# A change to a kernel

A Trainium2 kernel in raw Bass. Each change is traced through the code before it is run; then its result is given, and at the end why.

## The inputs

From the reference program:

~~~python
D_MODEL = 1024
BATCH = 1
SEQ = 512
DEPTH = 2
N_MIXERS = 3
POOL_WINDOWS = (2, 4, 8, 16)
POOL_GROUPS = len(POOL_WINDOWS)
POOL_GROUP_DIM = D_MODEL // POOL_GROUPS
SGU_CHUNK = 128
SGU_WIDTH = D_MODEL
SGU_HEAD_DIM = 128
SGU_HEADS = SGU_WIDTH // SGU_HEAD_DIM
MLA_HEADS = 16
MLA_Q_LORA = 256
MLA_KV_LORA = 128
MLA_NOPE = 128
MLA_ROPE = 64
MLA_V = 128
ROPE_THETA = 10000.0
Q_BLOCK = 128
D_FF = 4 * D_MODEL
RMS_EPS = 1e-6
LN_EPS = 1e-5
MAX_POS_OFFSET = 4096
N_POOL_LAYERS = len(range(0, DEPTH, N_MIXERS))
N_SGU_LAYERS = len(range(1, DEPTH, N_MIXERS))
N_MLA_LAYERS = len(range(2, DEPTH, N_MIXERS))
DEPTH_2 = 1
HEAD_DIM = 64
D_ATTN = D_MODEL // 2
D_RWKV = D_MODEL - D_ATTN
N_Q_HEADS = D_ATTN // HEAD_DIM
N_KV_HEADS = max(1, N_Q_HEADS // 4)
Q_PER_KV = N_Q_HEADS // N_KV_HEADS
D_KV = N_KV_HEADS * HEAD_DIM
WINDOW = 128
BLOCK = 128
N_BUCKETS = 32
MAX_DISTANCE = 128
N_RWKV_HEADS = D_RWKV // HEAD_DIM
LORA_DECAY = 64
LORA_ICLR = 64
LORA_GATE = 128
def setup_inputs(seed=0):
    out = dict(first_inputs(seed))
    for name, value in second_inputs(seed + 1).items():
        if name != "x":
            out[name + "_2"] = value
    return out
def setup_inputs(seed=0):
    import zlib
    import numpy as np
    out = dict(_drawn_inputs(seed))
    spreads = {}
    factors = {'sgu_ln_g': 2.818,
     'sgu_ln_b': 8.0,
     'norm_mix_post_2': 3.461,
     'norm_ffn_pre_2': 3.413,
     'norm_ffn_post_2': 4.987,
     'sinks_2': 8.0,
     'ln_x_g_2': 4.145,
     'ln_x_b_2': 4.465,
     'conv_b_2': 3.446}
    for name, (base, spread) in spreads.items():
        noise = np.random.default_rng([zlib.crc32(name.encode()), seed]).standard_normal(out[name].shape)
        drawn = base * np.exp(spread * noise) if base else spread * noise
        out[name] = __import__('jax').numpy.asarray(drawn.astype(out[name].dtype))
    for name, factor in factors.items():
        out[name] = (out[name] * factor).astype(out[name].dtype)
    return out
~~~

## The kernel

This version passes the check below. Parts that the changes do not touch are left out, as marked.

~~~python
import math
from contextlib import ExitStack
import numpy as np
import concourse.bass as bass
from concourse import mybir
F32 = mybir.dt.float32
FR = mybir.dt.float32r
ACT = mybir.ActivationFunctionType
ALU = mybir.AluOpType
AX = mybir.AxisListType.X
P = 128
D = 1024
DT = D // P
T = 512
DFF = 4096
POOL_WINDOWS = (2, 4, 8, 16)
RMS_EPS = 1e-6
# ... lines 18 to 26 left out
VEC_AT = {}
_at = 0
for _name, _rows in VECS:
    VEC_AT[_name] = _at
# ... lines 31 to 40 left out
def constants():
    r = np.arange(P)
    row, col = r[:, None], r[None, :]
# ... lines 44 to 70 left out
SLABS = {"mlp0": 0, "sgu_in": 32, "sgu_out": 40, "mlp1": 44, "proj": 76, "w_out": 86, "ffn": 90}
N_SLABS = 138
GROUPS = {"mlp0": 0, "sgu_in": 12, "sgu_out": 16, "mlp1": 18, "proj": 30, "w_out": 35, "ffn": 37}
PROJ_TILES = ((18, 19, 10, 11), (12, 13, 4, 5), (0, 1, 2, 3), (6, 7, 8, 9), (14, 15, 16, 17))
UNITS = 8
LOOKED_AHEAD = 1
def emptied_by():
# ... lines 78 to 84 stand in the diff
        table.append([])
        for e in tiles:
# ... lines 87 to 101 left out
WIDE = wide_uses()
WIDE_AT = {use: x for x, use in enumerate(WIDE)}
WIDE_EMPTIER = {"values": "act", "scores": "dve", "pair_b": "dve", "pair_k": "dve", "rows": "act", "probs": "act",
                "gate": "act", "bonus": "dve", "attn": "act"}
WIDE_EMPTIED = [(WIDE_EMPTIER[name], sum(WIDE_EMPTIER[n] == WIDE_EMPTIER[name] for n, _ in WIDE[:x + 1]))
                for x, (name, _) in enumerate(WIDE)]
ADA_RING = 4
# ... lines 109 to 119 stand in the diff
    "act": ("silu_made", "table_made", "bs_copied", "v_rooted", "second_rooted", "scale_copied", "first_copied", "decay_copied", "rates_copied", "keys_squared",
            "key_norms_rooted", "o_squared", "o_rooted"),
# ... lines 122 to 136 left out
class Tally:
    def __init__(self, sem):
        self.sem, self.n = sem, 0
    def on(self, ins):
        ins.then_inc(self.sem, 1)
        self.n += 1
        return self.n
class Places:
    def __init__(self, nc):
        def keep(name, shape, dt=F32):
            return nc.alloc_sbuf_tensor(name, shape, dt)
        self.xT = keep("xT", [P, DT, T])
# ... lines 149 to 152 left out
        self.gain = keep("gain", [P, 48])
        self.rstd_diag = keep("rstd_diag", [P, 4, P])
        self.rstd_rows = keep("rstd_rows", [P, 4])
        self.scale_rows = keep("scale_rows", [P, 2, 4])
        self.tmp = keep("tmp", [P, 2, T])
        self.sink = keep("sink", [P, 8])
        self.c_act = keep("c_act", [P, DT])
# ... lines 160 to 165 stand in the diff
            def place(name, shape, dt=F32):
                return stack.enter_context(nc.sbuf_tensor(name, shape, dt, side=side) if side
                                           else nc.sbuf_tensor(name, shape, dt))
            return stack, place
        def rings(n):
            stack, place = stage(self)
# ... lines 172 to 175 left out
        s, place = stage(self)
# ... lines 177 to 187 left out
        early, place = stage(self)
        self.h_hi = place("h_hi", [P, DT, T], FR)
        self.h_lo = place("h_lo", [P, DT, T], FR)
        s, place = stage(self)
# ... lines 192 to 197 left out
        s, place = stage(self)
# ... lines 199 to 210 left out
        s, place = stage(self)
# ... lines 212 to 215 left out
        s, place = stage(self)
        self.lora = place("lora", [P, T])
        self.scale = place("scale", [P, T])
        s.close()
        mixer, place = stage(self, "right")
        self.ar = place("ar", [P, 4, 2, T])
        self.kkT = place("kkT", [P, 4, T])
        self.vvT = place("vvT", [P, 4, T])
        self.bT = place("bT", [P, 4, T])
        self.gT = place("gT", [P, 4, T])
        self.bonus = place("bonus", [P, 4, T])
# ... lines 227 to 233 left out
        s, place_s = stage(self, "right")
# ... lines 235 to 239 left out
        self.bias = place_brief("bias", [P, 8, 256])
# ... lines 241 to 243 left out
        late, place = stage(self)
        self.attnT = place("attnT", [P, 4, T])
        self.o_rows = place("o_rows", [P, 4, 8, 64])
        s, place_s = stage(self)
# ... lines 248 to 270 left out
        m_parts, place = stage(self)
        self.m_hi = place("m_hi", [P, DT, T], FR)
        self.m_lo = place("m_lo", [P, DT, T], FR)
        s, place_s = stage(self)
        self.o_sq = place_s("o_sq", [P, 4, 8, 64])
        self.gs = place_s("gs", [P, 2, 4, 8])
# ... lines 277 to 283 stand in the diff
        late.close()
        mixer.close()
        ring = rings(2)
        s, place = stage(self)
        self.f_hi = place("f_hi", [P, DT, T], FR)
# ... lines 289 to 305 stand in the diff
        return hi[:, s % 2], lo[:, s % 2]
    def block(self, u):
# ... lines 308 to 311 left out
    def col(self, name, k):
        return self.vec[:, VEC_AT[name] + k:VEC_AT[name] + k + 1]
    def modv(self, layer, part, k):
        a = 54 * layer + 8 * part + k
        return self.mod[:, a:a + 1]
# ... lines 317 to 324 stand in the diff
    if norm in ADDED_ON_POOL:
        return "pool_added", 7 * ADDED_ON_POOL.index(norm) + k
    return "dve_added", sum(additions(n) for n in ADDED_ON_DVE[:ADDED_ON_DVE.index(norm)]) + k
def slab_sources(t):
    def block(w, k, cols):
        return w[512 * k:512 * k + 512, cols].rearrange("(k p) n -> p k n", p=P)
    def linear(w, kslabs, groups, k0=0):
# ... lines 332 to 336 left out
    def ffn():
        up, down = t["w_ffn_up_2"], t["w_ffn_down_2"]
        out = []
        for half in range(2):
# ... lines 341 to 377 left out
def sync_program(sy, t, out, m, sem):
    sy.dma_start(m.const[:, 0:P], t["const"][:, 0:P]).then_inc(sem("ident_in"), 16)
    sy.dma_start(m.vec_rows[:, :, :], t["vecs"].rearrange("(j p) n -> p j n", p=P)).then_inc(sem("vec_in"), 16)
# ... lines 381 to 390 left out
    for s, parts in enumerate(slab_sources(t)):
        if s == SLABS["w_out"]:
            blocks_in(sy, t, m, sem)
        if s >= 2:
            sy.wait_ge(sem("hi_made"), s - 1)
            sy.wait_ge(sem("lo_made"), s - 1)
        if len(parts) == 1:
            (cols, src), = parts
            for k in (0, 2):
                sy.dma_start(m.raw[:, s % 2, k:k + 2, cols], src[:, k:k + 2]).then_inc(sem(f"raw_in{s % 2}"), 16)
        else:
            for cols, src in parts:
                sy.dma_start(m.raw[:, s % 2, :, cols], src).then_inc(sem(f"raw_in{s % 2}"), 16)
        if s == SLABS["w_out"]:
# ... lines 405 to 415 stand in the diff
        engine, count = EMPTIED[group][n]
        te.wait_ge(sem(f"{engine}_emptied"), count)
    def slab(s, group, hi, lo, first, last, before_k=None, before_n=None, weights_stationary=True, k_outer=False, after_n=None):
# ... lines 419 to 421 left out
        order = [(n, k) for k in range(4) for n in range(4)] if k_outer else [(n, k) for n in range(4) for k in range(4)]
# ... lines 423 to 441 left out
    def norm_mean(norm, squares):
        name, count = added(norm, additions(norm))
        te.wait_ge(sem(name), count)
        apart = norm in LAST_APART
        for j in range(4):
            mm = te.matmul(bank[:, 4, j:j + 1], squares[:, 3, P * j:P * j + P], m.mean_ones[:, 0:1], start=j == 0, stop=not apart,
                           skip_group_check=True)
        if apart:
            te.wait_ge(sem("squared"), 8 * norm + 8)
# ... lines 451 to 463 stand in the diff
        te.matmul(m.rstd_bank, ones[:, :], m.rstd_diag[:, :, :].rearrange("p j t -> p (j t)"),
                  start=True, stop=True).then_inc(sem("spread"), 1)
    def normed(norm, k):
        te.wait_ge(sem("normed_hi"), 8 * NORMED[norm] + k + 1)
        te.wait_ge(sem("normed_lo"), 8 * NORMED[norm] + k + 1)
# ... lines 469 to 471 left out
        mm = te.transpose(bank[:, 7, P * j:P * j + P], m.vec_rows[:, j], ident)
# ... lines 473 to 524 left out
                te.wait_ge(sem("x_mixed"), 2 * g - 1 + n)
# ... lines 526 to 538 left out
    def mlp(layer, norm, next_norm, u_hi, u_lo, sq, beside=None):
        s0, g0 = SLABS[f"mlp{layer}"], GROUPS[f"mlp{layer}"]
        norm_spread(norm)
        for half in range(2):
            for g in range(4):
                group, s = g0 + 6 * half + g, s0 + 16 * half + 2 * g
                for k in range(2):
                    def before_n(n):
# ... lines 547 to 549 left out
                            te.wait_ge(sem("x_mixed"), 8)
                    def before_k(kk):
# ... lines 552 to 554 left out
            for g in range(2):
                group, s = g0 + 6 * half + 4 + g, s0 + 16 * half + 8 + 4 * g
                for k in range(4):
                    def before_n(n):
                        emptied(group - 1, n)
                    def before_k(kk):
# ... lines 561 to 585 left out
    def two_slabs(name, g, hi, lo, before_k=None, weights_stationary=True, k_outer=False, beside=None):
        group, s = GROUPS[name] + g, SLABS[name] + 2 * g
        for k in range(2):
            def before_n(n):
# ... lines 590 to 681 left out
    def blocks(part):
# ... lines 683 to 686 left out
        for j in (2 * part, 2 * part + 1):
            tok = slice(P * j, P * j + P)
# ... lines 689 to 695 left out
    for place in range(5):
        group, s = GROUPS["proj"] + place, SLABS["proj"] + 2 * place
        for k in range(2):
            def before_n(n):
                emptied(group - 1, n)
            def before_k(kk):
# ... lines 702 to 723 left out
        n, half = divmod(it, 2)
# ... lines 725 to 731 left out
        mm.then_inc(sem("wide_full"), 1)
# ... lines 733 to 738 left out
        mm.then_inc(sem("wide_full"), 1)
    def values(it):
        n, half = divmod(it, 2)
        te.wait_ge(sem("wide_emptied_act"), WIDE_EMPTIED[WIDE_AT["probs", it]][1])
# ... lines 743 to 754 left out
        mm.then_inc(sem("wide_full"), 1)
    def pair(name, u, stationary):
        j, i0, slot = m.block(u)
        tok = slice(P * j, P * j + P)
# ... lines 759 to 762 left out
        mm.then_inc(sem("wide_full"), 1)
    def rows(u):
        j, i0, slot = m.block(u)
        tok = slice(P * j, P * j + P)
        b = wide("rows", u)
        te.wait_ge(sem("kend_made"), u + 1)
# ... lines 769 to 773 left out
        mm.then_inc(sem("wide_full"), 1)
    def key_values(u):
        slot = m.block(u)[2]
        te.wait_ge(sem("wide_emptied_dve"), WIDE_EMPTIED[WIDE_AT["pair_k", u]][1])
        te.wait_ge(sem("wide_emptied_act"), WIDE_EMPTIED[WIDE_AT["rows", u]][1])
# ... lines 779 to 789 left out
            te.wait_ge(sem("pt_made"), u)
# ... lines 791 to 852 left out
        te.wait_ge(sem("pt_made"), u + 1)
        before = 2 * u if c else 2 * (u - 2) + 1
# ... lines 855 to 874 left out
        mm.then_inc(sem("wide_full"), 1)
# ... lines 876 to 880 left out
        mm.then_inc(sem("wide_full"), 1)
# ... lines 882 to 885 left out
        mm.then_inc(sem("wide_full"), 1)
# ... lines 887 to 896 left out
    for u in range(UNITS):
# ... lines 898 to 920 left out
        step(u, 0)
# ... lines 922 to 927 stand in the diff
            mm = te.transpose(bank[:, 4 + i, P * j:P * j + P], m.o_rows[:, j].rearrange("p h d -> p (h d)")[:, P * i:P * i + P], ident)
# ... lines 929 to 932 left out
    for g in range(2):
        group, s = GROUPS["w_out"] + g, SLABS["w_out"] + 2 * g
        for k in range(2):
            def before_n(n):
# ... lines 937 to 953 stand in the diff
            group, s = g0 + 10 * half + i, s0 + 24 * half + 2 * i
            for k in range(2):
# ... lines 956 to 962 stand in the diff
            group, s = g0 + 10 * half + 8 + g, s0 + 24 * half + 16 + 4 * g
            for k in range(4):
                def before_n(n):
                    emptied(group - 1, n)
                def before_k(kk):
# ... lines 968 to 983 stand in the diff
    def split_to(until):
        for s in range(made["slabs"], min(until + 1, N_SLABS)):
# ... lines 986 to 989 left out
            se.activation(m.ring(s)[0], m.raw[:, slot], ACT.Copy).then_inc(sem("hi_made"), 1)
            made["slabs"] = s + 1
    def emptied(group, n):
        engine, count = EMPTIED[group][n]
        se.wait_ge(sem(f"{engine}_emptied"), count)
    def full(last_slab, group, n):
        if n < 3:
            se.wait_ge(sem("tile_full"), 3 * group + n + 1)
# ... lines 998 to 1006 stand in the diff
        place = squares[:, (k - 1) % 3] if k else squares[:, 3]
        se.activation(place, src, ACT.Square).then_inc(sem("squared"), 1)
    def root(norm):
        se.wait_ge(sem("meaned"), norm + 1)
        se.activation(m.rstd_rows[:, :], bank[:, 4, 0:4], ACT.Sqrt, bias=m.eps[:, 0:1]).then_inc(sem("rooted"), 1)
    def normalise_hi(norm, hi, shift=None):
        for k in range(DT):
            se.wait_ge(sem("scaled"), 8 * NORMED[norm] + k + 1)
            if shift:
                ins = se.activation(hi[:, k], m.tmp[:, k % 2], ACT.Identity, bias=shift(k))
            else:
                ins = se.activation(hi[:, k], m.tmp[:, k % 2], ACT.Copy)
            ins.then_inc(sem("normed_hi"), 1)
# ... lines 1020 to 1042 left out
        se.activation(m.h[:, k, 16:], m.tmp[:, k % 2], ACT.Identity, bias=m.modv(0, 0, k)).then_inc(sem("h_made"), 1)
# ... lines 1044 to 1046 left out
    se.wait_ge(sem("x_mixed"), 8)
# ... lines 1048 to 1052 left out
        for half in range(2):
# ... lines 1054 to 1062 left out
                    se.activation(m.tmp[:, n % 2], bank[:, n], ACT.Relu).then_inc(sem("act_emptied"), 1)
# ... lines 1064 to 1092 left out
        place = m.tmp[:, (o - 1) % 2] if o else m.first_rstd
# ... lines 1094 to 1106 left out
        s, group = SLABS["sgu_in"] + 2 * g, GROUPS["sgu_in"] + g
# ... lines 1108 to 1120 left out
            se.activation(place, bank[:, n], ACT.Gelu).then_inc(sem("act_emptied"), 1)
# ... lines 1122 to 1176 left out
        s, group = SLABS["proj"] + 2 * place, GROUPS["proj"] + place
# ... lines 1178 to 1185 left out
                se.activation(dest[o], bank[:, n], ACT.Copy, scale=0.125 if o < 4 else 1.0).then_inc(sem("act_emptied"), 1)
# ... lines 1187 to 1202 left out
    se.wait_ge(sem("spread"), NORM_FINAL + 1)
# ... lines 1204 to 1222 left out
    def wide_full(name, u):
        x = WIDE_AT[name, u]
        se.wait_ge(sem("wide_full"), x + 1)
        return 2 * (x % 2)
    def exps(it, heads):
        n, half = divmod(it, 2)
# ... lines 1229 to 1231 left out
        for i in heads:
            ins = se.activation(m.scores[:, i, j0:], m.scores[:, i, j0:], ACT.Exp, bias=sm[:, 1, i:i + 1],
                                accum_out=sm[:, 3, i:i + 1])
# ... lines 1235 to 1241 left out
        se.activation(m.p_t[:, j0:].rearrange("p q i t -> p q (i t)"), bank[:, b + j0:b + 2], ACT.Copy).then_inc(sem("wide_emptied_act"), 1)
# ... lines 1243 to 1250 left out
                      flat[:, 768:1024].rearrange("p (i h d) -> p i h d", i=2, h=2), ACT.Copy).then_inc(sem("wide_emptied_act"), 1)
# ... lines 1252 to 1255 left out
    def out_copy(u):
# ... lines 1257 to 1259 left out
        to = m.o_rows[:, j, 2 * i0:2 * i0 + 4].rearrange("p (i h) d -> p h i d", h=2)
# ... lines 1261 to 1272 left out
    se.activation(m.v_rows[:, :, :], bank[:, b].rearrange("p (n d) -> p n d", n=4), ACT.Copy).then_inc(sem("wide_emptied_act"), 1)
# ... lines 1274 to 1276 left out
    for u in range(UNITS):
# ... lines 1278 to 1291 left out
        else:
            for part in range(2):
                b = wide_full("gate", part)
                se.activation(m.gT[:, 2 * part:2 * part + 2], bank[:, b:b + 2], ACT.Copy).then_inc(sem("wide_emptied_act"), 1)
        if u % 2:
            n = u // 2
# ... lines 1298 to 1333 stand in the diff
        for i in range(8):
            s, group = s0 + 2 * i, g0 + i
            split_to(s + 2)
            for n in range(4):
# ... lines 1338 to 1341 left out
                se.activation(m.conv[:, n], bank[:, n], ACT.Identity, scale=m.col("conv_w_2", 128 + place),
                              bias=m.col("conv_b_2", place)).then_inc(sem("conv_started"), 1)
            split_to(s + 3)
            for n in range(2):
                tile = 16 * half + 2 * i + n
                emptied(group, n)
                se.activation(m.conv[:, n], m.conv[:, n], ACT.Gelu_apprx_tanh).then_inc(sem("gate_made"), 1)
                se.wait_ge(sem("f_made"), tile + 1)
                se.activation(m.u3_hi[:, 2 * i + n], m.conv[:, n], ACT.Copy).then_inc(sem("f_hi_made"), 1)
        for g in range(2):
            s, group = s0 + 16 + 4 * g, g0 + 8 + g
            for k in range(4):
# ... lines 1354 to 1369 stand in the diff
def vector_program(ve, t, m, sem):
    bank, ident = m.bank, m.ident
    own = Tally(sem("dve_step"))
# ... lines 1373 to 1385 left out
    def emptied(group, n):
        engine, count = EMPTIED[group][n]
        ve.wait_ge(sem(f"{engine}_emptied"), count)
    def inverse_and_diagonal(norm):
        ve.wait_ge(sem("rooted"), norm + 1)
        n = own.on(ve.reciprocal(m.rstd_rows[:, :], m.rstd_rows[:, :]))
        ve.wait_ge(own.sem, n)
        ve.tensor_tensor(m.rstd_diag[:, :, :], ident.unsqueeze(1).broadcast_to([P, 4, P]),
                         m.rstd_rows[:, :].unsqueeze(2).broadcast_to([P, 4, P]), ALU.mult).then_inc(sem("diag_made"), 1)
    def add_square(norm, k, squares):
        before = 8 * norm + k + 1
        ve.wait_ge(sem("squared"), before)
        if k > 1:
            name, count = added(norm, k - 1)
            ve.wait_ge(sem(name), count)
        ve.tensor_tensor(squares[:, 3], squares[:, 3], squares[:, (k - 1) % 3], ALU.add).then_inc(sem("dve_added"), 1)
    def normalise_lo(norm, src, lo, hi, gain, shift=None):
        at = 8 * NORMED[norm]
        ve.wait_ge(sem("spread"), norm + 1)
        def scale(k):
            if k >= 2:
                ve.wait_ge(sem("normed_hi"), at + k - 1)
                ve.wait_ge(sem("normed_lo"), at + k - 1)
            ve.scalar_tensor_tensor(out=m.tmp[:, k % 2], in0=src[:, k], scalar=gain(k), in1=m.rstd_bank,
                                    op0=ALU.mult, op1=ALU.mult).then_inc(sem("scaled"), 1)
        scale(0)
        for k in range(DT):
            if k + 1 < DT:
                scale(k + 1)
            ve.wait_ge(sem("scaled"), at + k + 1)
            ve.wait_ge(sem("normed_hi"), at + k + 1)
            if shift:
                ins = ve.scalar_tensor_tensor(out=lo[:, k], in0=m.tmp[:, k % 2], scalar=shift(k), in1=hi[:, k].bitcast(F32),
                                              op0=ALU.add, op1=ALU.subtract)
            else:
                ins = ve.tensor_tensor(lo[:, k], m.tmp[:, k % 2], hi[:, k].bitcast(F32), ALU.subtract)
            ins.then_inc(sem("normed_lo"), 1)
# ... lines 1423 to 1447 left out
        return ve.scalar_tensor_tensor(out=m.gain[:, at:at + 8], in0=m.mod[:, scale_at:scale_at + 8], scalar=1.0,
                                       in1=m.vec[:, norm_at:norm_at + 8], op0=ALU.add, op1=ALU.mult)
# ... lines 1450 to 1462 left out
    ve.wait_ge(sem("spread"), 1)
    for k in range(DT):
        if k >= 2:
            ve.wait_ge(sem("h_made"), k - 1)
        ve.scalar_tensor_tensor(out=m.tmp[:, k % 2], in0=m.xT[:, k], scalar=m.gain[:, k:k + 1], in1=m.rstd_bank,
                                op0=ALU.mult, op1=ALU.mult).then_inc(sem("h_scaled"), 1)
# ... lines 1469 to 1476 left out
        ve.scalar_tensor_tensor(out=m.pooled[:, 2 * g:2 * g + 2], in0=source[:, :, 16:], scalar=1.0 / POOL_WINDOWS[g], in1=hg,
                                op0=ALU.mult, op1=ALU.subtract)
        inv_count = m.cst("pool_inv", 16 * g, 16).unsqueeze(1).broadcast_to([P, 2, 16])
        ve.wait_ge(sem("h_made"), 8)
# ... lines 1481 to 1488 left out
                                    op0=ALU.mult, op1=ALU.add).then_inc(sem("x_mixed"), 1)
# ... lines 1490 to 1520 left out
    def mlp(layer, norm, next_norm, gain, shift, u_hi, u_lo, sq, beside=None):
# ... lines 1522 to 1524 left out
        for half in range(2):
# ... lines 1526 to 1530 left out
                    ve.wait_ge(sem("act_emptied"), EMPTIED[g0 + 6 * half + g][n][1])
# ... lines 1532 to 1553 left out
                                            op0=ALU.mult, op1=ALU.add).then_inc(sem("dve_emptied"), 1)
# ... lines 1555 to 1564 left out
        ve.scalar_tensor_tensor(out=m.h_lo[:, o], in0=m.xT[:, o], scalar=m.gain[:, 40 + o:41 + o], in1=m.h_hi[:, o].bitcast(F32),
                                op0=ALU.mult, op1=ALU.subtract).then_inc(sem("gained_lo"), 1)
# ... lines 1567 to 1648 left out
        s, group = SLABS["sgu_out"] + 2 * g, GROUPS["sgu_out"] + g
# ... lines 1650 to 1658 left out
                                    op0=ALU.mult, op1=ALU.add).then_inc(sem("dve_emptied"), 1)
# ... lines 1660 to 1694 left out
                                        in1=dest[o][:, 1:], op0=ALU.mult, op1=ALU.add).then_inc(sem("dve_emptied"), 1)
# ... lines 1696 to 1718 left out
    def keys_decayed():
# ... lines 1720 to 1726 left out
        for i in range(4):
            ins = ve.tensor_tensor(kk4[:, i, :, 1:], kk4[:, i, :, 1:], cum4[:, i, :, 0:63], ALU.mult)
# ... lines 1729 to 1735 left out
    def r_decayed():
        for i in range(4):
            ve.wait_ge(sem("dve_emptied"), EMPTIED[GROUPS["proj"] + 3][i][1])
            ins = ve.tensor_tensor(m.rT[:, i], m.rT[:, i], m.cum[:, i], ALU.mult)
        ins.then_inc(sem("r_decayed"), 1)
    def inverses(high, low):
# ... lines 1742 to 1744 left out
        for r in range(high, low - 1, -1):
# ... lines 1746 to 1751 left out
            ins = ve.tensor_tensor(m.y[:, 0:r, r:32], m.y[:, 0:r, r:32], part, ALU.subtract)
# ... lines 1753 to 1759 left out
        ve.tensor_tensor(m.bT[:, n], bank[:, n], m.scale[:, :], ALU.mult).then_inc(sem("dve_emptied"), 1)
# ... lines 1761 to 1764 left out
        ve.scalar_tensor_tensor(out=dest[o][:, 1:], in0=m.bT[:, n, 0:T - 1], scalar=m.col("rwkv_shift_mix_2", o - 6),
                                in1=dest[o][:, 1:], op0=ALU.mult, op1=ALU.add).then_inc(sem("first_shifted"), 1)
# ... lines 1767 to 1827 left out
    def wide_full(name, u):
# ... lines 1829 to 1872 left out
    def unit_ends(u):
        j, i0, slot = m.block(u)
        tok = slice(P * j, P * j + P)
# ... lines 1876 to 1880 left out
        for c in range(2):
            b, at = ((4, 256), (5, 256))[c]
            ins = ve.tensor_tensor(m.pt[:, :, c], m.pdiag[:, :, c], bank[:, b, at:at + 128].rearrange("p (i k) -> p i k", i=2), ALU.add)
# ... lines 1884 to 1894 left out
    for u in range(UNITS):
# ... lines 1896 to 1912 left out
        if u + 2 == UNITS:
            ve.wait_ge(sem("blocks_in"), 128)
            for i in range(4):
                ins = ve.scalar_tensor_tensor(out=m.bonus[:, i], in0=m.rT[:, i], scalar=m.col("r_k_2", i), in1=m.kkT[:, i],
# ... lines 1917 to 1939 left out
    ve.wait_ge(sem("wide_emptied_act"), WIDE_EMPTIED[WIDE_AT["gate", 1]][1])
    n = own.on(ve.tensor_tensor(m.oT[:, :, :], m.oT[:, :, :], m.bonus[:, :, :], ALU.add))
    ve.wait_ge(own.sem, n)
    ve.tensor_tensor(m.oT[:, :, :], m.oT[:, :, :], m.gT[:, :, :], ALU.mult).then_inc(sem("o_gated"), 1)
    ve.wait_ge(sem("mix_hi"), 1)
    ve.tensor_tensor(m.m_lo[:, 0:4], m.attnT[:, :, :], m.m_hi[:, 0:4].bitcast(F32), ALU.subtract).then_inc(sem("mix_lo"), 1)
# ... lines 1946 to 1971 stand in the diff
        for i in range(8):
            s, group = s0 + 2 * i, g0 + i
# ... lines 1974 to 1983 left out
            for n in range(2):
# ... lines 1985 to 1987 left out
                ve.tensor_tensor(m.conv[:, n], m.conv[:, n], m.conv[:, 2 + n], ALU.mult).then_inc(sem("f_made"), 1)
                ve.wait_ge(sem("f_made"), tile + 1)
                ve.wait_ge(sem("f_hi_made"), tile + 1)
                ve.tensor_tensor(m.u3_lo[:, 2 * i + n], m.conv[:, n], m.u3_hi[:, 2 * i + n].bitcast(F32), ALU.subtract).then_inc(sem("f_lo_made"), 1)
        for g in range(2):
            s, group = s0 + 16 + 4 * g, g0 + 8 + g
# ... lines 1994 to 2017 stand in the diff
    ge.dma_start(m.sink[:, :], t["sinks_2"].broadcast_to([P, 8])).then_inc(sem("rel_in"), 16)
    ge.dma_start(m.pool_w[:, :, :, :].rearrange("p g k n -> p (g k) n"),
                 t["pool_w"][0].rearrange("g (k p) n -> p (g k) n", p=P)).then_inc(sem("pool_w_in"), 16)
    def add_square(norm, k, squares):
        ge.wait_ge(sem("squared"), 8 * norm + k + 1)
        if k > 1:
            name, count = added(norm, k - 1)
            ge.wait_ge(sem(name), count)
        ge.tensor_tensor(squares[:, 3], squares[:, 3], squares[:, (k - 1) % 3], ALU.add).then_inc(sem("pool_added"), 1)
# ... lines 2027 to 2079 left out
    def unit_scaled(u):
# ... lines 2081 to 2086 left out
        for q, src in enumerate((m.kkT, m.bT)):
            ins = ge.tensor_tensor(m.kend[:, q].rearrange("p i (c s) -> p i c s", c=2),
                                   src[:, i0:i0 + 2, P * j:P * j + P].rearrange("p i (c s) -> p i c s", c=2),
                                   pc.unsqueeze(3).broadcast_to([P, 2, 2, 64]), ALU.mult)
        ins.then_inc(sem("kend_made"), 1)
        if u:
            ge.wait_ge(sem("pt_made"), u)
        ge.tensor_tensor(m.pdiag[:, :, :, :], m.cst("ident64").unsqueeze(1).unsqueeze(1).broadcast_to([P, 2, 2, 64]),
                         pc.unsqueeze(3).broadcast_to([P, 2, 2, 64]), ALU.mult).then_inc(sem("pdiag_made"), 1)
    ge.wait_ge(sem("slab_used"), SLABS["w_out"])
# ... lines 2097 to 2102 stand in the diff
    scalar_program(nc.scalar, t, m, sem)
    vector_program(nc.vector, t, m, sem)
# ... lines 2105 to 2111 left out
def laid_out(inputs):
# ... lines 2113 to 2117 left out
    w_in, w_out = arrays["w_in_2"].copy(), arrays["w_out_2"].copy()
# ... lines 2119 to 2142 left out
~~~

## The check

Each version is built for the chip and then run in the instruction-level simulator with its race detector on. The run must end, and the outputs must be finite and agree with the reference within bounds. A version can fail by a data race, a semaphore race, a deadlock, NaN or inf, wrong values, a read of memory that it has not written, or a refusal by the build. The simulator fills memory that was never written with NaN and refuses most reads of bytes that still belong to an earlier tile.

## Change 1, to the kernel above

~~~diff
--- before.py
+++ after.py
@@ -78,7 +78,7 @@
     mlp = (["act"] * 4 + ["dve"] * 2) * 2
     groups = [[e] * 4 for e in mlp + ["act"] * 4 + ["dve"] * 2 + mlp]
     groups += [["act" if o < 6 else "dve" for o in tiles] for tiles in PROJ_TILES]
-    groups += [["act"] * 4] * 2 + [["dve"] * 4] * 20
+    groups += [["dve"] * 4] * 22
     count = {"act": 0, "dve": 0}
     table = []
     for tiles in groups:
@@ -109,11 +109,11 @@
 ADA_ON_DVE = (0, 2, 3, 5, 6, 7, 9, 10, 11)
 ADA_ON_PE = (1, 4, 8)
 ADA1_LOADS = 24
-NORM_MIX0, NORM_MLP0, NORM_MIX1, NORM_MLP1, NORM_FINAL, NORM_POST, NORM_FFN, NORM_LAST = range(8)
+NORM_MIX0, NORM_MLP0, NORM_MIX1, NORM_MLP1, NORM_FINAL = range(5)
 ADDED_ON_POOL = (NORM_MIX0,)
-ADDED_ON_DVE = (NORM_MLP0, NORM_MIX1, NORM_MLP1, NORM_FINAL, NORM_POST, NORM_LAST)
+ADDED_ON_DVE = (NORM_MLP0, NORM_MIX1, NORM_MLP1, NORM_FINAL)
 NORM_PROJ = "proj"
-NORMED = {NORM_MLP0: 0, NORM_MIX1: 1, NORM_MLP1: 2, NORM_PROJ: 3, NORM_FFN: 4}
+NORMED = {NORM_MLP0: 0, NORM_MIX1: 1, NORM_MLP1: 2, NORM_PROJ: 3}
 MILESTONES = {
     "pe": ("vec_turned", "looked_up", "ws_turned", "bs_spread", "ws_summed", "second_meaned", "scale_spread", "decay_full", "rates_full",
             "key_norms_full", "key_norms_turned"),
@@ -160,6 +160,7 @@
         self.mean_ones = keep("mean_ones", [P, P])
         self.ones = keep("ones", [P, P])
         self.eps = keep("eps", [P, 3])
+        self.row_ms = keep("row_ms", [P, 5, 4])
         self.bank = nc.alloc_psum_tensor("bank", [P, 8, 512], F32)
         def stage(to, side=None):
             stack = ExitStack()
@@ -277,7 +278,7 @@
         self.oT = place_s("oT", [P, 4, T])
         s.close()
         s, place_s = stage(self)
-        self.mixed = place_s("mixed", [P, DT, T])
+        self.mixed = place_s("mixed", [P, 4, D])
         s.close()
         m_parts.close()
         ring.close()
@@ -289,17 +290,17 @@
         self.f_lo = place("f_lo", [P, DT, T], FR)
         self.u3_hi = place("u3_hi", [P, 16, T], FR)
         self.u3_lo = place("u3_lo", [P, 16, T], FR)
-        self.f = place("f", [P, DT, T])
+        self.f = place("f", [P, 4, D])
         self.conv = place("conv", [P, 4, T])
-        s.close()
-        s, place = stage(self)
-        self.sq_f = place("sq_f", [P, DT, T])
-        self.rows_out = place("rows_out", [P, 4, D])
+        self.last_g = place("last_g", [P, D])
         s.close()
         self.ident = self.cst("ident")
         self.rstd_bank = self.bank[:, 5]
         self.rT = self.ar[:, :, 1]
         self.kk = self.ar[:, :, 0]
+        self.x_before = self.ar[:, :, :, :].rearrange("p i a t -> p i (a t)")
+        self.x_rows2 = self.xT[:, :, :].rearrange("p (n k) t -> p n (k t)", n=4)
+        self.post_g, self.pre_g = (self.bT[:, 2 * q:2 * q + 2].rearrange("p i t -> p (i t)") for q in range(2))
         self.first_rstd = self.rstd_diag[:, :, :].rearrange("p j t -> p (j t)")
     def ring(self, s):
         hi, lo = self.rings[0 if s < SLABS["w_out"] else 1 if s < SLABS["ffn"] else 2]
@@ -317,8 +318,7 @@
     def ada_slot(self, g):
         n = g % ADA_RING
         return self.ada_ring[:, n] if n < ADA_RING - 1 else self.x_rows[:, :, :].rearrange("p j (a n) -> p (j a) n", a=2)
-LAST_APART = (NORM_MIX1, NORM_MLP1, NORM_POST, NORM_LAST)
-SUMMED_ON_PE = (NORM_FFN,)
+LAST_APART = (NORM_MIX1, NORM_MLP1)
 def additions(norm):
     return 6 if norm in LAST_APART else 7
 def added(norm, k):
@@ -405,11 +405,10 @@
             bias_in(sy, t, m, sem)
         elif s == SLABS["w_out"] + 1:
             inverses_in(sy, t, m, sem)
-    for half in range(2):
-        cols = slice(512 * half, 512 * half + 512)
-        sy.wait_ge(sem("rows_turned_out"), 4 * half + 4)
-        sy.dma_start(out[0].rearrange("(j p) n -> p j n", p=P)[:, :, cols], m.rows_out[:, :, cols]).then_inc(sem("stored"), 16)
-    sy.wait_ge(sem("stored"), 32)
+    for n in range(4):
+        sy.wait_ge(sem("x_finished"), n + 1)
+        sy.dma_start(out[0, P * n:P * n + P], m.f[:, n]).then_inc(sem("stored"), 16)
+    sy.wait_ge(sem("stored"), 64)
 def tensor_program(te, t, m, sem):
     bank, ident, ones = m.bank, m.ident, m.ones
     def emptied(group, n):
@@ -451,13 +450,6 @@
             for j in range(4):
                 mm = te.matmul(bank[:, 4, j:j + 1], squares[:, 0, P * j:P * j + P], m.mean_ones[:, 0:1], start=False, stop=True,
                                skip_group_check=True)
-        mm.then_inc(sem("meaned"), 1)
-    def norm_mean_of_all(norm, squares):
-        for k in range(DT):
-            te.wait_ge(sem("squared"), 8 * norm + k + 1)
-            for j in range(4):
-                mm = te.matmul(bank[:, 4, j:j + 1], squares[:, k, P * j:P * j + P], m.mean_ones[:, 0:1], start=k == 0 and j == 0,
-                               stop=k == DT - 1, skip_group_check=True)
         mm.then_inc(sem("meaned"), 1)
     def norm_spread(norm):
         te.wait_ge(sem("diag_made"), norm + 1)
@@ -922,6 +914,18 @@
         if u % 2:
             attn_back(u // 2)
     step(UNITS - 1, 1)
+    def x_to_rows(j):
+        if j >= 2:
+            te.wait_ge(sem("x_rowed"), j - 1)
+        else:
+            te.wait_ge(sem("wide_emptied_act"), WIDE_EMPTIED[WIDE_AT["attn", 3]][1])
+            te.wait_ge(sem("wide_emptied_dve"), WIDE_EMPTIED[WIDE_AT["bonus", 1]][1])
+        te.wait_ge(sem("x_final"), DT)
+        for k in range(DT):
+            mm = te.transpose(bank[:, 2 * (j % 2) + k // 4, P * (k % 4):P * (k % 4) + P], m.xT[:, k, P * j:P * j + P], ident)
+        mm.then_inc(sem("x_to_rows"), 1)
+    for j in range(4):
+        x_to_rows(j)
     te.wait_ge(sem("o_scaled"), MILESTONE["o_scaled"])
     for i in range(4):
         for j in range(4):
@@ -937,17 +941,19 @@
                 if g:
                     emptied(group - 1, n)
                 else:
-                    te.wait_ge(sem("wide_emptied_act"), WIDE_EMPTIED[WIDE_AT["attn", 3]][1])
-                    te.wait_ge(sem("wide_emptied_dve"), WIDE_EMPTIED[WIDE_AT["bonus", 1]][1])
+                    te.wait_ge(sem("x_rowed"), 3 + n // 2)
             def before_k(kk):
                 mix_ready(4 * k + kk)
             slab(s + k, group, m.m_hi[:, 4 * k:4 * k + 4], m.m_lo[:, 4 * k:4 * k + 4], k == 0, k == 1,
-                 before_k if g == 0 else None, before_n, k_outer=g == 0 and k == 0)
-    squares = m.ar[:, :, :, :].rearrange("p i a t -> p (i a) t")
-    norm_mean(NORM_POST, squares)
-    norm_spread(NORM_POST)
-    norm_mean_of_all(NORM_FFN, squares)
-    norm_spread(NORM_FFN)
+                 before_k if g == 0 else None, before_n, weights_stationary=False, k_outer=g == 0 and k == 0)
+    for n in range(4):
+        te.wait_ge(sem("rows_normed"), n + 1)
+        if n >= 2:
+            te.wait_ge(sem("f_in_lo"), n - 1)
+        b = 4 + 2 * (n % 2)
+        for k in range(DT):
+            mm = te.transpose(bank[:, b + k // 4, P * (k % 4):P * (k % 4) + P], m.mixed[:, n, P * k:P * k + P], ident)
+        mm.then_inc(sem("h_turned"), 1)
     s0, g0 = SLABS["ffn"], GROUPS["ffn"]
     for half in range(2):
         for i in range(8):
@@ -956,7 +962,9 @@
                 def before_n(n):
                     emptied(group - 1, n)
                 def before_k(kk):
-                    normed(NORM_FFN, 4 * k + kk)
+                    if k == 0 and kk == 0:
+                        te.wait_ge(sem("f_in_hi"), 4)
+                        te.wait_ge(sem("f_in_lo"), 4)
                 slab(s + k, group, m.f_hi[:, 4 * k:4 * k + 4], m.f_lo[:, 4 * k:4 * k + 4], k == 0, k == 1,
                      before_k if half == 0 and i == 0 else None, before_n)
         for g in range(2):
@@ -968,16 +976,7 @@
                     te.wait_ge(sem("f_hi_made"), 16 * half + 4 * k + kk + 1)
                     te.wait_ge(sem("f_lo_made"), 16 * half + 4 * k + kk + 1)
                 slab(s + k, group, m.u3_hi[:, 4 * k:4 * k + 4], m.u3_lo[:, 4 * k:4 * k + 4], k == 0, k == 3,
-                     before_k if g == 0 else None, before_n, k_outer=g == 0 and k == 0)
-    norm_mean(NORM_LAST, m.conv)
-    norm_spread(NORM_LAST)
-    for k in range(DT):
-        te.wait_ge(sem("x_finished"), k + 1)
-        if k >= 2:
-            te.wait_ge(sem("rows_turned_out"), k - 1)
-        for j in range(4):
-            mm = te.transpose(bank[:, 6 + k % 2, P * j:P * j + P], m.xT[:, k, P * j:P * j + P], ident)
-        mm.then_inc(sem("x_turned_back"), 1)
+                     before_k if g == 0 else None, before_n, weights_stationary=False, k_outer=g == 0 and k == 0)
 def scalar_program(se, t, m, sem):
     bank = m.bank
     made = {"slabs": 0}
@@ -998,9 +997,6 @@
         else:
             se.wait_ge(sem("slab_used"), last_slab + 1)
     def square(norm, k, src, squares):
-        if norm in SUMMED_ON_PE:
-            se.activation(squares[:, k], src, ACT.Square).then_inc(sem("squared"), 1)
-            return
         if k >= 4:
             name, count = added(norm, k - 3)
             se.wait_ge(sem(name), count)
@@ -1298,36 +1294,59 @@
             b = wide_full("attn", n)
             se.activation(m.attnT[:, :, P * n:P * n + P], bank[:, b].rearrange("p (i t) -> p i t", i=4), ACT.Copy).then_inc(sem("wide_emptied_act"), 1)
     out_copy(UNITS - 1)
+    def x_rowed(j):
+        if j == 0:
+            se.wait_ge(sem("pt_made"), UNITS)
+        se.wait_ge(sem("x_to_rows"), j + 1)
+        b = 2 * (j % 2)
+        se.activation(m.x_before[:, j], bank[:, b:b + 2].rearrange("p b t -> p (b t)"), ACT.Copy).then_inc(sem("x_rowed"), 1)
+    x_rowed(0)
+    x_rowed(1)
     se.wait_ge(sem("o_centred"), MILESTONE["o_centred"])
     o32, q32 = (a[:, :, :, :].rearrange("p j h d -> p (j h) d") for a in (m.o_rows, m.o_sq))
     se.activation(q32, o32, ACT.Square).then_inc(sem("o_squared"), 1)
+    x_rowed(2)
+    x_rowed(3)
     var = m.gs[:, 1].rearrange("p j h -> p (j h)")
     se.wait_ge(sem("o_varied"), MILESTONE["o_varied"])
     se.activation(var, var, ACT.Sqrt, scale=1.0 / 64, bias=m.eps[:, 2:3]).then_inc(sem("o_rooted"), 1)
     se.activation(m.m_hi[:, 0:4], m.attnT[:, :, :], ACT.Copy).then_inc(sem("mix_hi"), 1)
     se.wait_ge(sem("o_gated"), MILESTONE["o_gated"])
     se.activation(m.m_hi[:, 4:8], m.oT[:, :, :], ACT.Copy).then_inc(sem("mix_hi"), 1)
-    squares = m.ar[:, :, :, :].rearrange("p i a t -> p (i a) t")
     se.wait_ge(sem("mix_lo"), 2)
+    def post_rooted(n):
+        se.wait_ge(sem("post_squared"), 5 + n)
+        if n == 0:
+            se.wait_ge(sem("post_half"), 1)
+        se.activation(m.row_ms[:, 1, n:n + 1], m.row_ms[:, 1, n:n + 1], ACT.Sqrt, scale=1.0 / D,
+                      bias=m.row_ms[:, 0, n:n + 1]).then_inc(sem("post_rooted"), 1)
+    def ffn_rooted(n):
+        se.wait_ge(sem("x_mixed2"), n + 1)
+        se.activation(m.kkT[:, 0:2].rearrange("p i t -> p (i t)"), m.x_rows2[:, n], ACT.Square, accum_out=m.row_ms[:, 2, n:n + 1]).then_inc(sem("ffn_squared"), 1)
+        se.wait_ge(sem("ffn_squared"), n + 1)
+        se.activation(m.row_ms[:, 2, n:n + 1], m.row_ms[:, 2, n:n + 1], ACT.Sqrt, scale=1.0 / D, bias=m.eps[:, 0:1]).then_inc(sem("ffn_rooted"), 1)
+    def f_in_hi(n):
+        se.wait_ge(sem("h_turned"), n + 1)
+        b = 4 + 2 * (n % 2)
+        se.activation(m.f_hi[:, :, P * n:P * n + P], bank[:, b:b + 2].rearrange("p b (k t) -> p (b k) t", t=P), ACT.Copy).then_inc(sem("f_in_hi"), 1)
     for g in range(2):
         s, group = SLABS["w_out"] + 2 * g, GROUPS["w_out"] + g
         for k in range(2):
             split_to(s + k + 1)
-            if g and k == 0:
-                for o in range(4):
-                    emptied(group - 1, o)
-                    square(NORM_POST, o, m.mixed[:, o], squares)
         for n in range(4):
             full(s + 1, group, n)
+            se.activation(m.kkT[:, n], bank[:, n], ACT.Square, accum_out=m.row_ms[:, g, n:n + 1]).then_inc(sem("post_squared"), 1)
             if g:
-                square(NORM_POST, 4 + n, bank[:, n], squares)
-            se.activation(m.mixed[:, 4 * g + n], bank[:, n], ACT.Copy).then_inc(sem("act_emptied"), 1)
-    root(NORM_POST)
-    for k in range(DT):
-        se.wait_ge(sem("x_mixed2"), k + 1)
-        square(NORM_FFN, k, m.xT[:, k], squares)
-    root(NORM_FFN)
-    normalise_hi(NORM_FFN, m.f_hi)
+                post_rooted(n)
+                if n:
+                    ffn_rooted(n - 1)
+    f_in_hi(0)
+    ffn_rooted(3)
+    for n in range(1, 4):
+        f_in_hi(n)
+    def last_squared(g, n):
+        emptied(GROUPS["ffn"] + 18 + g, n)
+        se.activation(m.conv[:, n], m.f[:, n, 512 * g:512 * g + 512], ACT.Square, accum_out=m.row_ms[:, 3 + g, n:n + 1]).then_inc(sem("last_squared"), 1)
     for half in range(2):
         s0, g0 = SLABS["ffn"] + 24 * half, GROUPS["ffn"] + 10 * half
         split_to(s0 + 1)
@@ -1354,16 +1373,15 @@
                 split_to(s + k + 1)
                 if half and g and k == 0:
                     se.wait_ge(sem("f_lo_made"), 32)
-                    for o in range(4):
-                        emptied(group - 1, o)
-                        square(NORM_LAST, o, m.f[:, o], m.conv)
-    for o in range(4, 8):
-        emptied(GROUPS["ffn"] + 19, o - 4)
-        square(NORM_LAST, o, m.f[:, o], m.conv)
-    root(NORM_LAST)
-    for k in range(DT):
-        se.wait_ge(sem("x_turned_back"), k + 1)
-        se.activation(m.rows_out[:, :, P * k:P * k + P], bank[:, 6 + k % 2].rearrange("p (j f) -> p j f", j=4), ACT.Copy).then_inc(sem("rows_turned_out"), 1)
+                    for n in range(4):
+                        last_squared(0, n)
+    for n in range(4):
+        last_squared(1, n)
+        se.wait_ge(sem("last_squared"), 5 + n)
+        if n == 0:
+            se.wait_ge(sem("last_half"), 1)
+        se.activation(m.row_ms[:, 4, n:n + 1], m.row_ms[:, 4, n:n + 1], ACT.Sqrt, scale=1.0 / D,
+                      bias=m.row_ms[:, 3, n:n + 1]).then_inc(sem("last_rooted"), 1)
 def proj_dest(m):
     return ([m.qT[:, i] for i in range(4)] + [m.kT[:, :], m.vT[:, :]] + [m.rT[:, i] for i in range(4)] +
             [m.kkT[:, i] for i in range(4)] + [m.vvT[:, i] for i in range(4)] + [m.zT[:, i] for i in range(2)])
@@ -1946,26 +1964,59 @@
     ve.wait_ge(sem("o_gated"), MILESTONE["o_gated"])
     ve.wait_ge(sem("mix_hi"), 2)
     ve.tensor_tensor(m.m_lo[:, 4:8], m.oT[:, :, :], m.m_hi[:, 4:8].bitcast(F32), ALU.subtract).then_inc(sem("mix_lo"), 1)
-    squares = m.ar[:, :, :, :].rearrange("p i a t -> p (i a) t")
+    cols = [slice(512 * g, 512 * g + 512) for g in range(2)]
+    def post_gained(g, n):
+        ve.wait_ge(sem("post_squared"), 4 * g + n + 1)
+        if g == 0 and n == 0:
+            ve.wait_ge(sem("gains_in"), 32)
+        ve.tensor_tensor(m.mixed[:, n, cols[g]], bank[:, n], m.post_g[:, cols[g]], ALU.mult).then_inc(sem("dve_emptied"), 1)
+    def x_mixed(n):
+        ve.wait_ge(sem("post_rooted"), n + 1)
+        a = own.on(ve.reciprocal(m.row_ms[:, 1, n:n + 1], m.row_ms[:, 1, n:n + 1]))
+        ve.wait_ge(own.sem, a)
+        emptied(GROUPS["w_out"] + 1, n)
+        ve.wait_ge(sem("x_rowed"), 4)
+        ve.scalar_tensor_tensor(out=m.x_rows2[:, n], in0=m.mixed[:, n], scalar=m.row_ms[:, 1, n:n + 1], in1=m.x_before[:, n],
+                                op0=ALU.mult, op1=ALU.add).then_inc(sem("x_mixed2"), 1)
+    def h_made(n):
+        ve.wait_ge(sem("ffn_rooted"), n + 1)
+        a = own.on(ve.reciprocal(m.row_ms[:, 2, n:n + 1], m.row_ms[:, 2, n:n + 1]))
+        ve.wait_ge(own.sem, a)
+        ve.wait_ge(sem("x_mixed2"), n + 1)
+        ve.scalar_tensor_tensor(out=m.mixed[:, n], in0=m.x_rows2[:, n], scalar=m.row_ms[:, 2, n:n + 1], in1=m.pre_g,
+                                op0=ALU.mult, op1=ALU.mult).then_inc(sem("rows_normed"), 1)
+    def f_in_lo(n):
+        ve.wait_ge(sem("f_in_hi"), n + 1)
+        b, tok = 4 + 2 * (n % 2), slice(P * n, P * n + P)
+        ve.tensor_tensor(m.f_lo[:, :, tok], bank[:, b:b + 2].rearrange("p b (k t) -> p (b k) t", t=P),
+                         m.f_hi[:, :, tok].bitcast(F32), ALU.subtract).then_inc(sem("f_in_lo"), 1)
     for g in range(2):
         s = SLABS["w_out"] + 2 * g
         for k in range(2):
             split_to(s + k + 1)
             if g and k == 0:
-                for o in range(1, 4):
-                    add_square(NORM_POST, o, squares)
-    for o in range(4, 7):
-        add_square(NORM_POST, o, squares)
-    inverse_and_diagonal(NORM_POST)
-    ve.wait_ge(sem("spread"), NORM_POST + 1)
-    for k in range(DT):
-        n = own.on(ve.scalar_tensor_tensor(out=m.mixed[:, k], in0=m.mixed[:, k], scalar=m.col("norm_mix_post_2", k), in1=m.rstd_bank,
-                                           op0=ALU.mult, op1=ALU.mult))
-        ve.wait_ge(own.sem, n)
-        ve.wait_ge(sem("x_final"), k + 1)
-        ve.tensor_tensor(m.xT[:, k], m.xT[:, k], m.mixed[:, k], ALU.add).then_inc(sem("x_mixed2"), 1)
-    inverse_and_diagonal(NORM_FFN)
-    normalise_lo(NORM_FFN, m.xT, m.f_lo, m.f_hi, lambda k: m.col("norm_ffn_pre_2", k))
+                ve.wait_ge(sem("post_squared"), 4)
+                ve.tensor_scalar(m.row_ms[:, 0], m.row_ms[:, 0], 1.0 / D, RMS_EPS, ALU.mult, ALU.add).then_inc(sem("post_half"), 1)
+        for n in range(4):
+            post_gained(g, n)
+            if g:
+                x_mixed(n)
+                if n:
+                    h_made(n - 1)
+    f_in_lo(0)
+    h_made(3)
+    for n in range(1, 4):
+        f_in_lo(n)
+    def last_gained(g, n):
+        ve.wait_ge(sem("last_squared"), 4 * g + n + 1)
+        ve.tensor_tensor(m.f[:, n, cols[g]], m.f[:, n, cols[g]], m.last_g[:, cols[g]], ALU.mult).then_inc(sem("last_gained"), 1)
+    def finished(n):
+        ve.wait_ge(sem("last_rooted"), n + 1)
+        a = own.on(ve.reciprocal(m.row_ms[:, 4, n:n + 1], m.row_ms[:, 4, n:n + 1]))
+        ve.wait_ge(own.sem, a)
+        ve.wait_ge(sem("last_gained"), 5 + n)
+        ve.scalar_tensor_tensor(out=m.f[:, n], in0=m.f[:, n], scalar=m.row_ms[:, 4, n:n + 1], in1=m.x_rows2[:, n],
+                                op0=ALU.mult, op1=ALU.add).then_inc(sem("x_finished"), 1)
     for half in range(2):
         s0, g0 = SLABS["ffn"] + 24 * half, GROUPS["ffn"] + 10 * half
         split_to(s0 + 1)
@@ -1994,24 +2045,22 @@
             for k in range(4):
                 split_to(s + k + 1)
                 if half and g and k == 0:
-                    for o in range(1, 4):
-                        add_square(NORM_LAST, o, m.conv)
+                    ve.wait_ge(sem("last_squared"), 4)
+                    ve.tensor_scalar(m.row_ms[:, 3], m.row_ms[:, 3], 1.0 / D, RMS_EPS, ALU.mult, ALU.add).then_inc(sem("last_half"), 1)
+                    ve.wait_ge(sem("last_g_in"), 16)
+                    for n in range(4):
+                        last_gained(0, n)
             for n in range(4):
-                o = 4 * g + n
                 full(s + 3, group, n)
                 if half == 0:
-                    ve.tensor_copy(m.f[:, o], bank[:, n]).then_inc(sem("dve_emptied"), 1)
+                    ve.tensor_copy(m.f[:, n, cols[g]], bank[:, n]).then_inc(sem("dve_emptied"), 1)
                 else:
-                    ve.tensor_tensor(m.f[:, o], m.f[:, o], bank[:, n], ALU.add).then_inc(sem("dve_emptied"), 1)
-                    if g and n:
-                        add_square(NORM_LAST, o - 1, m.conv)
-    inverse_and_diagonal(NORM_LAST)
-    ve.wait_ge(sem("spread"), NORM_LAST + 1)
-    for k in range(DT):
-        n = own.on(ve.scalar_tensor_tensor(out=m.f[:, k], in0=m.f[:, k], scalar=m.col("norm_ffn_post_2", k), in1=m.rstd_bank,
-                                           op0=ALU.mult, op1=ALU.mult))
-        ve.wait_ge(own.sem, n)
-        ve.tensor_tensor(m.xT[:, k], m.xT[:, k], m.f[:, k], ALU.add).then_inc(sem("x_finished"), 1)
+                    ve.tensor_tensor(m.f[:, n, cols[g]], m.f[:, n, cols[g]], bank[:, n], ALU.add).then_inc(sem("dve_emptied"), 1)
+                    if g:
+                        if n:
+                            finished(n - 1)
+                        last_gained(1, n)
+    finished(3)
 def gpsimd_program(ge, t, m, sem):
     ge.dma_start(m.rel[0:32, :], t["rel_bias_2"]).then_inc(sem("rel_in"), 16)
     ge.dma_start(m.pooled[0:33, 6, 0:384], t["buckets"]).then_inc(sem("rel_in"), 16)
@@ -2097,6 +2146,15 @@
     unit_scaled(0)
     for u in range(1, UNITS):
         unit_scaled(u)
+    def gain(to, name):
+        a = VEC_AT[name]
+        return ge.dma_start(to, t["vecs"][a:a + 8].rearrange("r n -> (r n)").unsqueeze(0).broadcast_to([P, D]))
+    ge.wait_ge(sem("kend_made"), UNITS)
+    ge.wait_ge(sem("wide_full"), WIDE_AT["pair_b", UNITS - 1] + 1)
+    gain(m.post_g, "norm_mix_post_2").then_inc(sem("gains_in"), 16)
+    gain(m.pre_g, "norm_ffn_pre_2").then_inc(sem("gains_in"), 16)
+    ge.wait_ge(sem("f_in_lo"), 4)
+    gain(m.last_g[:, :], "norm_ffn_post_2").then_inc(sem("last_g_in"), 16)
 def program(nc, t, out):
     m, sem = Places(nc), Sems(nc)
     tensor_program(nc.tensor, t, m, sem)
~~~

### Trace

1. Hunks in order.
- The w_out entries of `groups` go from act to dve: 22 dve groups.
- Norm ids shrink to five; `NORMED`, `LAST_APART` and `SUMMED_ON_PE` follow.
- `row_ms` [P,5,4] is kept; `mixed` and `f` become [P,4,D]; `last_g` [P,D] is added; `sq_f` and `rows_out` go.
- Views: `x_before` on `ar`, `x_rows2` on `xT`, `post_g`/`pre_g` on `bT`.
- Sync stores four row tiles after `x_finished`.
- PE: `x_to_rows` in banks 0-3, `weights_stationary=False` for w_out and down, h transposes in banks 4-7; the norm matmuls go.
- ACT: `x_rowed`, squares with `accum_out`, roots, `f_in_hi`, `last_squared`.
- DVE: gains, reciprocals, `f_in_lo`, `finished`.
- Pool: three broadcast gain DMAs.

2. Are the emptied counts consistent? There are 35 groups before w_out, then 22, so 57. `GROUPS["ffn"] + 18 + g` is 55 and 56, the down groups of half 1 (37+10+8+g). `post_gained` increments `dve_emptied` eight times in the order g, n, as the table expects. The counts agree.

3. Do the x transposes meet live banks? j=0 writes banks 0,1 and j=1 banks 2,3, after emptying of attn 3 and bonus 1, the waits w_out had before. j=2 waits `x_rowed` 1 and j=3 waits 2. w_out waits `3 + n // 2`: banks 0,1 need 3 (j=2 copied), banks 2,3 need 4. Each reuse has its reader's completion in front of it.

4. Can moving these waits ahead of the o transposes deadlock? DVE must empty bonus 1 without needing `oT`. Those DVE lines are left out. `attn_back(3)` is issued before `step(UNITS - 1, 1)` and the wide slots alternate, so the pair attn 3 / bonus 1 as last holders of both slots suggests that bonus is emptied inside the unit loop. ACT empties gate before attn. Nothing printed forms a cycle; this stays a small open risk.
ACT then does `x_rowed(0)`, which needs `pt_made` 8. That comes from DVE's `unit_ends(7)`; PE's step(7,1), issued before the x transposes, waits for it too. `x_rowed(2)` follows `o_squared`; PE is at `x_to_rows(2)` or (3), needing only `x_rowed` 1 and 2. No loop.

5. Is `ar` free for `x_before`? PE's reads of `ar` are all issued before the x transposes, and PE matmuls complete in program order as the Trainium skill's TensorE page states, so `x_to_rows` covers them. DVE reads `rT` for bonus at u=6, before `unit_ends(7)`; `se.wait_ge(sem("pt_made"), UNITS)` covers that. `xT` is overwritten by rows only after `ve.wait_ge(sem("x_rowed"), 4)`, when every transpose has finished reading.

6. Is `bT` free for the gain DMAs, and `kkT` for squares? Pool waits `kend_made` 8 and `wide_full` past pair_b 7, so both printed readers of `bT` are done. Both DMAs count to 32 before `post_gained` reads. For `kkT`: kend precedes `pdiag_made`, used by `pt_made`; pair_k precedes the last step; bonus is on DVE before `pt_made`. ACT is past all of these.
The gain order is right: rows a..a+7 flattened give feature 128r+n, matching `m.col(name, k)`.

7. Do ACT's scratch writes race one another? g=1 n=0 rewrites `kkT[:, 0]`. It waits `tile_full`, whose matmul waited `emptied(group - 1, 0)`, whose DVE op waited `post_squared` 1; ordered. `ffn_rooted(0)` rewrites `kkT[:, 0:2]` after `post_rooted(1)` waited `post_squared` 6. `ffn_rooted` waits its own square. In `last_squared(1, n)`, `conv[:, n]` is rewritten after DVE passed `last_squared` 4. All closed.

8. The w_out loop by hand, g=1. n=0: ACT squares bank 0 (`post_squared` 5), waits `post_half` 1, roots. DVE set `post_half` after `post_squared` 4, at k=0, then gains bank 0, waits `post_rooted` 1, takes the reciprocal, waits its own step and both gained halves by `emptied`, and writes `x_rows2[:, 0]`. n=1: ACT squares and roots tile 1, then `ffn_rooted(0)` waits `x_mixed2` 1. DVE does gain 1, `x_mixed(1)`, `h_made(0)` waiting `ffn_rooted` 1. After n=3: ACT `f_in_hi(0)`, DVE `f_in_lo(0)`, then both do tile 3. PE needs `rows_normed` 1, present. No cycle. ACT and DVE never touch a bank together, since DVE waits `post_squared`; that is what the PSUM collision rule requires.

9. Values: sqrt(row1/D + (row0/D + eps)) is the RMS over 1024 columns; the last norm uses rows 3 and 4 likewise. The order is square, then gain, so gains do not enter the mean. Is uninitialised `row_ms` added to? `accum_out` is the sum of that instruction's results along the free dim, and `exps` uses it in the same form; whether a memset stands in front there is left out. The ScalarE tables page describes adding into the engine's accumulator, not into SBUF.

10. h transposes: n=0,2 in banks 4,5 and n=1,3 in 6,7; n≥2 waits `f_in_lo` n-1, so tile n-2 has been read by both engines. Earlier readers of banks 4-7 feed `oT`, before `mix_lo`. The view `p b (k t) -> p (b k) t` merges evenly (512 = 4×128), landing feature block k at tokens P*n. PE waits both `f_in` counts at 4 before the up matmuls.

11. Overlaid SBUF: `mixed` takes the place of `o_sq`/`oT`; its first write follows PE's w_out and therefore `mix_lo` 2 and `mix_hi` 2. `f_hi` writes follow `h_turned`, after all w_out matmuls. `last_g` is loaded after `f_in_lo` 4, when `pre_g`, `x_before` and `kkT` have no further use. Growth is 4 KiB plus 80 bytes, with 32 KiB of a later stage gone; the total cannot be formed from the printed lines.

12. Tail, half 1, g=1. DVE scales row 3 after `last_squared` 4, waits `last_g_in` 16, gains four tiles of columns 0-511. n=0: add, then `last_gained(1, 0)` waits `last_squared` 5, which needs only that add. n=1: add, `finished(0)` waits `last_rooted` 1 and `last_gained` 5, present. `finished(3)` ends; `x_finished` reaches 4 and sync stores 4×16=64. The scratch `conv` is free by `f_lo_made` 32.

13. Operand rules: each DVE op has at most one PSUM input, Pool touches none, and f32r views are read by `bitcast(F32)` as needed. `slab` with `weights_stationary=False` is an existing parameter whose lines are left out; tokens in partitions match `bank[:, n]` against `cols[g]`.

14. Weighing. No fault follows from the printed lines. The residual risks are bonus emptying (step 4), the slab body and space. The riskiest new access is ACT's write of `x_before` over `ar`; `se.wait_ge(sem("pt_made"), UNITS)` with the wait on `x_to_rows` closes it. The forecast is that the version passes.

Verdict before the run: it passes the check (chance of passing: 77 in 100).

### Result

The version passed the check. It also gave the right result on a Trainium2 chip.

## Why change 1 passed

A near version failed with a data race:

~~~text
RaceCondition: Single-core race (core 0)
READ(mixed) without proper synchronization with prior op WRITE(mixed) which is DVE instruction #1010, but this READ is only synchronized with DVE instructions through #1007.
Prior Instruction I-13050 : DVE TensorTensor wait:S[post_squared]>=5 out=[dt.float32@mixed_set+512:[[4096, 128], [1, 512]]] in=[dt.float32@bank_set:[[4096, 128], [1, 512]], dt.float32@bT_set+512:[[2048, 128], [1, 512]]] op=AluOpType.mult  update:S[dve_emptied]++1
[cut]
~~~

From that version to this one:

~~~diff
--- before.py
+++ after.py
@@ -948,5 +948,5 @@
                  before_k if g == 0 else None, before_n, weights_stationary=False, k_outer=g == 0 and k == 0)
     for n in range(4):
-        te.wait_ge(sem("h_made"), n + 1)
+        te.wait_ge(sem("rows_normed"), n + 1)
         if n >= 2:
             te.wait_ge(sem("f_in_lo"), n - 1)
@@ -1985,5 +1985,5 @@
         ve.wait_ge(sem("x_mixed2"), n + 1)
         ve.scalar_tensor_tensor(out=m.mixed[:, n], in0=m.x_rows2[:, n], scalar=m.row_ms[:, 2, n:n + 1], in1=m.pre_g,
-                                op0=ALU.mult, op1=ALU.mult).then_inc(sem("h_made"), 1)
+                                op0=ALU.mult, op1=ALU.mult).then_inc(sem("rows_normed"), 1)
     def f_in_lo(n):
         ve.wait_ge(sem("f_in_hi"), n + 1)
~~~

The place most easily broken is PE's read of `m.mixed[:, n]` for the h transposes. DVE writes that tile three times over: two column halves in `post_gained`, then the whole tile in `h_made(n)`. What orders PE behind them is `te.wait_ge(sem("rows_normed"), n + 1)`, met only by the increment on the last write of tile n; `x_mixed(n)` had waited for both halves by `emptied`.

The near version used the name `h_made` for this. That semaphore is already counted in the first layer: ACT's write of `m.h` ends in `.then_inc(sem("h_made"), 1)`, and DVE waits for it to reach 8. A wait for 1 to 4 was therefore met long before, and PE ran on after its w_out matmuls. The message fits: the unordered write is DVE #1010, a mult into `mixed_set+512` after `post_squared` 5, which is `post_gained(1, 0)`; the read is ordered only through #1007. The message names READ(mixed) without its instruction; PE's transpose of tile 0 is the likely one.

The rule comes from the code: a `wait_ge` on a semaphore that is never cleared orders nothing behind newer increments once older increments have reached its value. The passing version ran correctly on a chip; no chip run of the near one is shown.

The trace in hindsight. The forecast was right. Steps 7 and 8 decided it, following the row tiles through ACT and DVE; no step that the verdict rests on is false. Step 6 miscounts in "both printed readers of `bT`": the body of `pair` is left out, and the op that ends in `.then_inc(sem("first_shifted"), 1)` is another printed read of `bT`; DVE issues that one before its unit loop, so the conclusion stands. The gap is in step 8: "PE needs `rows_normed` 1, present" shows that the count arrives, not that nothing older can supply it. No step compared the new semaphore names with names already counted, which is the fault the near version had. Step 4 (where bonus is emptied), step 9 (whether `row_ms` needs a memset), step 11 (space) and step 13 (the slab body) rested on left-out lines; the pass settles those doubts for this version.

To carry over. When a change adds a semaphore by name to a kernel whose semaphores count upward through the whole program, search for earlier increments under that name: a low `wait_ge` on a reused one is already met and orders nothing behind the new increments.
